# A change to a kernel

A Trainium2 kernel in raw Bass. Each change is traced through the code before it is run; then its result is given, and at the end why.

## The inputs

From the reference program:

~~~python
D_MODEL = 2048
BATCH = 1
SEQ = 256
DEPTH = 1
SGU_WIDTH = D_MODEL // 2
SGU_CHUNK = 128
SGU_GROUPS = 8
SGU_GROUP_DIM = SGU_WIDTH // SGU_GROUPS
HY_WIDTH = D_MODEL // 2
HY_ORDER = 2
HY_SHORT = 3
HY_EMB = 33
HY_BANDS = (HY_EMB - 1) // 2
HY_FILTER_HIDDEN = 64
HY_DIRS = 2
HY_DECAY_TARGET = 1e-2
HY_FAST_DECAY = 0.3
HY_SLOW_DECAY = 1.5
HY_FILTER_INIT_SCALE = 0.05
N_BRANCHES = 2
D_FF = 4 * D_MODEL
IN_WIDTH = 2 * SGU_WIDTH + (HY_ORDER + 1) * HY_WIDTH + N_BRANCHES * D_MODEL
N_MOD = 6
DEEPNORM_ALPHA = (2.0 * DEPTH) ** 0.25
DEEPNORM_BETA = (8.0 * DEPTH) ** -0.25
LN_EPS = 1e-5
DEPTH_2 = 2
PLE_DIM = 256
POOL_EXPAND = 2
E_POOL = POOL_EXPAND * D_MODEL
POOL_WINDOWS = (2, 4, 8, 16)
N_POOL_GROUPS = len(POOL_WINDOWS)
G_POOL = E_POOL // N_POOL_GROUPS
N_HEADS = D_MODEL // 128
Q_RANK = 512
KV_RANK = 512
NOPE_DIM = 128
ROPE_DIM = 64
V_DIM = 128
QK_DIM = NOPE_DIM + ROPE_DIM
E_MLA = N_HEADS * V_DIM
ROPE_THETA = 10000.0
Q_BLOCK = 128
NEG_INF = -1e30
def setup_inputs(seed=0):
    out = dict(first_inputs(seed))
    for name, value in second_inputs(seed + 1).items():
        if name != "x":
            out[name + "_2"] = value
    return out
def setup_inputs(seed=0):
    import zlib
    import numpy as np
    out = dict(_drawn_inputs(seed))
    spreads = {}
    factors = {'b_ada': 4.589,
     'b_in': 8.0,
     'sgu_ln_g': 8.0,
     'sgu_ln_b': 8.0,
     'sgu_b': 8.0,
     'hy_conv_b': 8.0,
     'hy_w1': 5.372,
     'hy_b1': 8.0,
     'hy_w2': 4.528,
     'hy_b2': 8.0,
     'hy_freq': 8.0,
     'hy_w3': 4.513,
     'b_o': 4.278,
     'b_m1': 8.0,
     'b_m2': 3.976,
     'post_norm_2': 2.74,
     'pool_scale_2': 3.306,
     'mla_q_norm_2': 5.577,
     'mla_kv_norm_2': 3.804,
     'ple_norm_2': 23.172}
    for name, (base, spread) in spreads.items():
        noise = np.random.default_rng([zlib.crc32(name.encode()), seed]).standard_normal(out[name].shape)
        drawn = base * np.exp(spread * noise) if base else spread * noise
        out[name] = __import__('jax').numpy.asarray(drawn.astype(out[name].dtype))
    for name, factor in factors.items():
        out[name] = (out[name] * factor).astype(out[name].dtype)
    return out
~~~

## The kernel

This version passes the check below. Parts that the changes do not touch are left out, as marked.

~~~python
from contextlib import ExitStack
import math
import numpy as np
import concourse.bass as bass
from concourse import mybir
from concourse.alu_op_type import AluOpType as ALU
F32 = mybir.dt.float32
F32R = mybir.dt.float32r
I32 = mybir.dt.int32
ACT = mybir.ActivationFunctionType
AX = mybir.AxisListType
ds = bass.ds
P = 128
S = 256
D = 2048
KT = D // P
W1 = D // 2
FF = 4 * D
CH = 512
# ... lines 20 to 26 left out
NOPE, ROPE, VD = 128, 64, 128
# ... lines 28 to 30 left out
HID = 64
# ... lines 32 to 38 left out
def tables():
# ... lines 40 to 43 left out
    dft = np.stack([cos_tf, -sin_tf, (cos_tf / S).T, (-sin_tf / S).T])
# ... lines 45 to 49 left out
    deltas = np.abs(np.linspace(math.log(1e-2) / 1.5, math.log(1e-2) / 0.3, W1))[None, :]
    window = np.exp(-lin * deltas)
# ... lines 52 to 57 left out
    freq = (10000.0 ** (-np.arange(0, ROPE, 2, dtype=np.float32) / ROPE))[None, :]
    return {
        "k_dft": dft.astype(f32), "k_feats": feats.astype(f32), "k_window": window.astype(f32),
        "k_pool": pool.astype(f32), "k_freq": freq.astype(f32), "k_ident": np.eye(P, dtype=f32),
# ... lines 62 to 64 left out
STREAM = [
    ("first", 1, [("aaaaaawwaa", "")] * 4),
# ... lines 67 to 76 left out
class Stage:
    def __init__(self, kinds, first, rounds, chunks):
        self.first, self.rounds, self.chunks = first, rounds, chunks
# ... lines 80 to 93 left out
    def load(self, i, j):
        return self._line(lambda r: self.first + r * self.length + j, i)
    def before(self, kind, i, j):
        return self._line(lambda r: self.kinds[:self.first + r * self.length + j].count(kind), i)
    def slot(self, j):
        return (self.first + j) % SLOTS
    def landed(self, i, j):
        def parts(n):
            return sum(2 if m < FIRST_LOADS and self.kinds[m] == "a" else 1 for m in range(n % SLOTS, n + 1, SLOTS))
        return self._line(lambda r: 16 * parts(self.first + r * self.length + j), i)
    def freed(self, kind, i, j):
        return self._line(lambda r: self.kinds[:max(self.first + r * self.length + j - SLOTS + 1, 0)].count(kind),
                          i, at_least=True)
    def half(self, i, j):
        return self._line(lambda r: 2 * self.kinds[:self.first + r * self.length + j].count("w"), i)
    def half_slot(self, j, half):
        return (2 * self.kinds[:self.first + j].count("w") + half) % SLOTS
def stages():
    out, kinds = {}, "".join("".join(f + r for f, r in chunks) * n for _, n, chunks in STREAM)
    first = 0
    for name, rounds, chunks in STREAM:
        out[name] = Stage(kinds, first, rounds, chunks)
        first += rounds * out[name].length
# ... lines 117 to 129 left out
def block_kernel(nc, a, out):
    ctx = ExitStack()
    ST = stages()
    def sem(name):
        return ctx.enter_context(nc.semaphore(name))
    ctx.enter_context(nc.sbuf_tensor("slab", [P, 207 * KB // 4], F32))
    def at(name, kb, shape, dt=F32):
        return nc.alloc_sbuf_tensor_at(name, [P, *shape], dt, offset=16512 + int(kb * KB))
    raw = [at(f"raw{i}", 8 * i, [UNIT]) for i in range(SLOTS)]
    w_hi = [at(f"w_hi{i}", 32 + 4 * i, [HALF], F32R) for i in range(SLOTS)]
    w_lo = [at(f"w_lo{i}", 48 + 4 * i, [HALF], F32R) for i in range(SLOTS)]
    res = at("res", 64, [2, D])
    x_hi = at("x_hi", 80, [KT, S], F32R)
    xT = at("xT", 80, [KT, S])
    x_lo = at("x_lo", 96, [KT, S], F32R)
    ya_hi = at("ya_hi", 148, [W1 // P, S], F32R)
    ya_lo = at("ya_lo", 156, [W1 // P, S], F32R)
    acc = [at("ada_acc0", 112, [D]), at("ada_acc1", 120, [D])]
    group_acc = [at(f"group_acc{i}", 112 + 4 * i, [2 * CH]) for i in range(2)]
    dft = at("dft", 128, [4, 2, S])
# ... lines 150 to 155 stand in the diff
    hid_arg = at("hid_arg", 166, [S])
    hid_n = at("hid_n", 167, [S])
    sgu_raw = at("sgu_raw", 168, [8, P])
    h_dif = at("h_dif", 172, [2, CH])
    h_sum = at("h_sum", 176, [2, CH])
    spec_out = [at("spec_out0", 180, [4, CH]), at("spec_out1", 64, [4, CH])]
    vu = at("vu", 140, [2, 2, W1])
    sgu_g = at("sgu_g", 156, [W1])
    sgu_b = at("sgu_b", 160, [W1])
    z_fm = [at(f"z_fm{i}", 176 + 4 * i, [4, S]) for i in range(2)]
    hy = [at(f"hy{i}", 64 + 100 * i, [3, 4, S]) for i in range(2)]
    hy_r = [at(f"hy_r{i}", 64 + 100 * i, [3, 4, S], F32R) for i in range(2)]
    hy_tm = at("hy_tm", 76, [2, CH])
    spec = at("spec", 136, [4, CH])
    prod_re = at("prod_re", 144, [2, CH])
    gate_out = [at("gate_out0", 184, [2, CH]), at("gate_out1", 176, [2, CH])]
    gate_in = [at("gate_in0", 136, [2, 2, CH]), at("gate_in1", 180, [2, 2, CH])]
# ... lines 173 to 241 left out
    freq = at("freq", 189, [ROPE // 2])
# ... lines 243 to 255 left out
    COL = dict(pool_scale=0, q_norm=32, kv_norm=36, sgu_b=40, c=48, ln1_g=64, ln1_b=80, b1=96, b2=97, freq=98, skip=100)
    CONV = dict(z=0, w=24, b=96)
    ps = ctx.enter_context(nc.psum_tensor("ps", [P, 8, CH], F32))
    fm_ps = [ps[:, 4 + 2 * g:6 + 2 * g, :].rearrange("p a (b s) -> p (a b) s", s=S) for g in range(2)]
    xT_ps = [ps[:, 2 + 4 * g:4 + 4 * g, :].rearrange("p a (b s) -> p (a b) s", s=S) for g in range(2)]
    spec_dram = nc.dram_tensor("spec_dram", [2, 2, P, 4 * CH], F32).ap()
    gate_dram = nc.dram_tensor("gate_dram", [S, 2 * D], F32).ap()
    raw_full = [sem(f"raw_full{i}") for i in range(SLOTS)]
    hi_split = sem("hi_split")
    lo_split = sem("lo_split")
    first_done = sem("first_done")
    half_used = sem("half_used")
    ada_added = sem("ada_added")
    acc_zeroed = sem("acc_zeroed")
    acc_ready = [sem(f"acc_ready{i}") for i in range(2)]
    ada_summed = sem("ada_summed")
    mod_ready = sem("mod_ready")
    pair_empty = sem("pair_empty")
    fm_full = sem("fm_full")
    fm_empty = sem("fm_empty")
    fm_hi = sem("fm_hi")
# ... lines 277 to 282 stand in the diff
    vectors_out = sem("vectors_out")
    sgu_wT_out = sem("sgu_wT_out")
    setup_tr = sem("setup_tr")
    rows_zeroed = sem("rows_zeroed")
    ones_set = sem("ones_set")
    c_sig = sem("c_sig")
    cond_ready = sem("cond_ready")
    hid_mm = sem("hid_mm")
    hid_red = sem("hid_red")
# ... lines 292 to 298 stand in the diff
    group_summed = sem("group_summed")
    mod_group = sem("mod_group")
    h_scaled = sem("h_scaled")
    h_hi = sem("h_hi")
    h_lo = sem("h_lo")
    spec_mm = sem("spec_mm")
    spec_copied = sem("spec_copied")
    spec_stored = [sem(f"spec_stored{i}") for i in range(2)]
    bias_full = [sem(f"bias_full{i}") for i in range(2)]
    gelu_done = sem("gelu_done")
    sgu_consts = sem("sgu_consts")
    v_step = sem("v_step")
    s_step = sem("s_step")
    g_step = sem("g_step")
    var_ready = sem("var_ready")
    std_ready = sem("std_ready")
# ... lines 315 to 384 left out
    N_VECTORS = 20
    ADA_COLS = [0, 1, 3, 2, 4, 5]
    ADA_ACC = [0, 1, 1, 0, 1, 0]
    ADA_NTH = [0, 0, 1, 1, 2, 2]
    IN_COLS = ([W1, W1 + CH, 0, CH] + [2 * W1 + W1 * part_n + CH * b for b in range(2) for part_n in range(3)] +
               [5 * W1 + CH * n for n in range(8)])
# ... lines 391 to 409 left out
    def cols(c):
        return slice(c * CH, (c + 1) * CH)
# ... lines 412 to 419 left out
    def _(sync):
# ... lines 421 to 440 left out
        def by_chunk(w, q, col, kts=4, width=CH):
            return w.rearrange("(k p) n -> p k n", p=P)[:, kts * q:kts * (q + 1), ds(col, width)]
        w_ada = a["w_ada"][0].rearrange("(k p) n -> p k n", p=P)
        def ada(n, block_n):
            col = ADA_COLS[block_n] * D
            return w_ada[:, ds(n, 1), col:col + D]
        def load_bias(n, col):
# ... lines 448 to 450 left out
            sync.dma_start(bias_bc[slot][:], a["b_in"][0, col:col + CH].partition_broadcast(P)) \
# ... lines 452 to 455 left out
        st = ST["first"]
# ... lines 457 to 527 left out
        def chunks(st, w, col):
            per = KT // 4
            rounds(sync, st, lambda i: [load(st, i, j, by_chunk(w, j % per, i * (2 * CH) + (j // per) * CH + col))
# ... lines 531 to 573 left out
            sync.dma_start(rows_out[:, t, cols(3)], res[:, t, cols(3)]).then_inc(out_stored, 16)
        sync.wait_ge(out_stored, 80)
    @block.gpsimd
    def _(pool):
        steps = [0]
        def then(ins):
            steps[0] += 1
            ins.then_inc(g_step, 1)
            pool.wait_ge(g_step, steps[0])
        nc.gpsimd.memset(rows_b[:], 0.0).then_inc(rows_zeroed, 1)
        nc.gpsimd.memset(ones[:], 1.0).then_inc(ones_set, 1)
        nc.gpsimd.memset(ones_m[:], 1.0).then_inc(ones_set, 1)
        nc.gpsimd.memset(eps[:, 0:1], RMS_EPS).then_inc(ones_set, 1)
        nc.gpsimd.memset(eps[:, 1:2], LN_EPS).then_inc(ones_set, 1)
        def start_acc(b):
            buf = acc[ADA_ACC[b]]
            nc.gpsimd.memset(buf[:], 0.0).then_inc(acc_zeroed, 1)
# ... lines 591 to 598 stand in the diff
            (sgu_raw[:], a["sgu_w"][0].rearrange("g q p -> q g p")),
# ... lines 600 to 606 stand in the diff
        start_acc(3)
        def load_spec(n):
            b, o = n // 2, n % 2
            pool.dma_start(spec[:].rearrange("p a n -> p (a n)"), spec_dram[o, b]).then_inc(spec_in, 16)
        for slot in range(2):
            pool.wait_ge(spec_stored[slot], 32)
        pool.wait_ge(fm_full, 6)
        load_spec(0)
        pool.wait_ge(mod_ready, 1)
        start_acc(4)
        pool.wait_ge(hy_i, 1)
        load_spec(1)
        pool.wait_ge(fm_full, 7)
        load_spec(2)
        pool.wait_ge(hy_i, 2)
        load_spec(3)
        for i in range(4):
# ... lines 624 to 638 left out
        pool.dma_start(bias_o[:], a["b_o"][0].partition_broadcast(P)).then_inc(bias_o_in, 16)
# ... lines 640 to 644 left out
        def load_ln(c):
            for n, name in enumerate(("ln1_g", "ln1_b", "b_m2")):
                pool.dma_start(lnp[c % 2][:, n], a[name][0, cols(c)].partition_broadcast(P)).then_inc(ln_in[c % 2], 16)
# ... lines 648 to 655 left out
        pool.dma_start(ln2_g[:], a["ln2_g"][0].partition_broadcast(P)).then_inc(ln2_in, 16)
        pool.dma_start(ln2_b[:], a["ln2_b"][0].partition_broadcast(P)).then_inc(ln2_in, 16)
# ... lines 658 to 663 left out
        pool.dma_start(post_g[0][:], a["post_norm_2"][0].partition_broadcast(P)).then_inc(post_in[0], 16)
# ... lines 665 to 670 left out
        pool.dma_start(post_g[1][:], a["post_norm_2"][1].partition_broadcast(P)).then_inc(post_in[1], 16)
    @block.tensor
    def _(pe):
        mm = nc.tensor.matmul
        def products(st, i, j, half, kt, hi, lo, banks, first, last, tiles=(0, 1)):
            slot = st.half_slot(j, half)
            pe.wait_ge(lo_split, st.half(i, j) + half + 1)
            for c in range(2):
                wh, wl = (w[slot][:, c * CH:(c + 1) * CH] for w in (w_hi, w_lo))
                k = kt + c if isinstance(kt, int) else kt[0]
                start, stop = (first and c == 0, last and c == 1) if isinstance(kt, int) else (first, last)
                for t in tiles:
# ... lines 683 to 685 left out
                    mm(bank, xh, wl, start=start, stop=False)
                    mm(bank, xh, wh, start=False, stop=False)
                    ins = mm(bank, xl, wh, start=False, stop=stop)
# ... lines 689 to 742 left out
        def chunk_fm(st, i, c, m):
# ... lines 744 to 746 left out
            for kind in "".join(st.chunks[c]):
                if kind == "w":
                    for half in range(2):
                        slot = st.half_slot(j, half)
                        pe.wait_ge(lo_split, st.half(i, j) + half + 1)
                        for e in range(2):
                            k = kt + e
                            for ct in range(4):
                                wh, wl = (w[slot][:, e * CH + ct * P:e * CH + (ct + 1) * P] for w in (w_hi, w_lo))
                                to = ps[:, 2 * (m % 2) + ct // 2, ct % 2 * S:(ct % 2 + 1) * S]
                                mm(to, wl, x_hi[:, k, :], start=k == 0 and ct % 2 == 0, stop=False,
                                   skip_group_check=True)
                                mm(to, wh, x_hi[:, k, :], start=False, stop=False, skip_group_check=True)
                                ins = mm(to, wh, x_lo[:, k, :], start=False, stop=k == KT - 1,
# ... lines 761 to 764 left out
        def turn(g, src, q, slot=None):
# ... lines 766 to 777 left out
                    ins = nc.tensor.transpose(fm_ps[g % 2][:, k, t * P:(t + 1) * P],
                                              q_tm[:, t, 4 * q + k, 0:VD], ident[:])
            ins.then_inc(fm_full, 1)
        def ada_sum(b, bank):
            pe.wait_ge(ada_added, 16 * (b + 1))
            for k in range(KT):
                ins = mm(ps[:, bank, k:k + 1], acc[ADA_ACC[b]][:, k * P:(k + 1) * P], ones[:, 0:1],
                         start=True, stop=True)
            ins.then_inc(ada_summed, 1)
        pe.wait_ge(ident_in, 16)
        pe.wait_ge(c_in, 16)
        nc.tensor.transpose(ps[:, 4, 0:KT], c_rows[0:KT, :], ident[0:KT, 0:KT]).then_inc(c_turned, 1)
        pe.wait_ge(vectors_in, 16 * N_VECTORS)
        nc.tensor.transpose(ps[:, 5, 0:P], rows_a[:], ident[:])
        nc.tensor.transpose(ps[:, 5, P:2 * P], rows_b[:], ident[:])
        nc.tensor.transpose(ps[:, 5, 3 * P:3 * P + 120], rows_c[0:120, :], ident[0:120, 0:120])
# ... lines 794 to 801 stand in the diff
            for k in range(4):
                for t in range(2):
                    ins = nc.tensor.transpose(xT_ps[q % 2][:, k, t * P:(t + 1) * P],
                                              res[:, t, (4 * q + k) * P:(4 * q + k + 1) * P], ident[:])
            ins.then_inc(fm_full, 1)
# ... lines 807 to 842 stand in the diff
            ins.then_inc(group_summed, 1)
# ... lines 844 to 849 stand in the diff
                pe.wait_ge(sgu_wT_out, 1)
# ... lines 851 to 858 stand in the diff
                    products(st, 0, 10 * q + 6 + c, half, 4 * q + 2 * half, x_hi, x_lo, pair(c),
                             q == 0 and half == 0, q == 3 and half == 1)
        st = ST["in_vu"]
        chunk(st, 0, 0, 2, 2, x_hi, x_lo)
        chunk(st, 0, 1, 3, 3, x_hi, x_lo)
        st = ST["in_h"]
        for i in range(2):
            for c in range(2):
                chunk_fm(st, i, c, 4 + 2 * i + c)
        pe.wait_ge(vn_ready, 2)
        for t in range(2):
            for g in range(8):
                ins = mm(ps[:, 4 + 2 * t + g // 4, (g % 4) * P:(g % 4 + 1) * P], sgu_wT[:, g],
                         vu[:, 0, t, g * P:(g + 1) * P], start=True, stop=True)
            ins.then_inc(sgu_mm, 1)
        st = ST["in_h2"]
# ... lines 875 to 894 left out
        def forward(n):
# ... lines 896 to 900 left out
            for m in range(2):
                for f in range(2):
                    for t in range(2):
                        ins = mm(ps[:, 4 + 2 * m + f, :], dft[:, m, t, f * P:(f + 1) * P], hy_tm[:, t, :],
                                 start=t == 0, stop=t == 1)
            ins.then_inc(hy_f, 1)
        def inverse(n):
            pe.wait_ge(hy_prod, n + 1)
            for ct in range(4):
                for m, part in enumerate((prod_re[:], spec[:, 2:4])):
                    for f in range(2):
                        ins = mm(ps[:, 4 + ct // 2, ct % 2 * S:(ct % 2 + 1) * S], part[:, f, ct * P:(ct + 1) * P],
                                 dft[:, 2 + m, f, :], start=m + f == 0, stop=m + f == 2)
# ... lines 914 to 926 left out
        for i in range(4):
            chunk(st, 0, 2 * i, i * 2 + 18, 0, ya_hi, ya_lo, W1 // P)
            if i == 0:
                pe.wait_ge(fm_lo, 8)
            if i == 1:
                pe.wait_ge(ada_added, 16 * 4)
                pe.wait_ge(fm_empty, 8)
                for n in range(4):
                    ins = mm(ps[:, 4 + n, :], ones_m[:], acc[0][:, n * CH:(n + 1) * CH], start=True, stop=True)
                ins.then_inc(ada_summed, 1)
            chunk(st, 0, 2 * i + 1, i * 2 + 19, 1, yb(1), yb(2), W1 // P)
# ... lines 938 to 985 left out
        for n in range(4):
            ins = mm(ps[:, 4 + n, :], ones_m[:], acc[0][:, n * CH:(n + 1) * CH], start=True, stop=True)
# ... lines 988 to 995 left out
        def pool_turn(g, n_group, c):
# ... lines 997 to 999 left out
            for k in range(4):
                f = slice(k * P, (k + 1) * P)
                m = pool_m[:, ds(n_group, 1)].rearrange("p a t s -> p (a t) s")
                mm(fm_ps[slot][:, k, 0:P], u[:, 0, f], m[:, 0, 0:P], start=True, stop=True)
                mm(fm_ps[slot][:, k, P:S], u[:, 0, f], m[:, 0, P:S], start=True, stop=False)
                ins = mm(fm_ps[slot][:, k, P:S], u[:, 1, f], m[:, 1, P:S], start=False, stop=True)
# ... lines 1006 to 1042 left out
        for layer in range(2):
# ... lines 1044 to 1076 left out
        for half in range(2):
            pe.wait_ge(lo_split, st.half(0, 0) + half + 1)
            slot = st.half_slot(0, half)
            for q in range(8):
# ... lines 1081 to 1083 left out
                mm(bank, wl, x_hi[:, k, :], start=k == 0, stop=False)
                mm(bank, wh, x_hi[:, k, :], start=False, stop=False)
                ins = mm(bank, wh, x_lo[:, k, :], start=False, stop=k == KT - 1)
# ... lines 1087 to 1119 left out
        def head_score(h):
# ... lines 1121 to 1125 left out
            for t in range(2):
                keys = slice(0, (t + 1) * P)
                bank = ps[:, 5, t * P:(2 * t + 1) * P]
                mm(bank, qk[:, 0, t * P:(t + 1) * P], qk[:, 1, keys], start=True, stop=False)
                ins = mm(bank, qp[:, t * P:(t + 1) * P], k_peT[:, keys], start=False, stop=True)
# ... lines 1131 to 1138 left out
        def head_value(h):
# ... lines 1140 to 1146 left out
            mm(ps[:, 7, 0:P], pt[:, 0], v[:, 0], start=True, stop=True)
            mm(ps[:, 7, P:2 * P], pt[:, 1], v[:, 0], start=True, stop=False)
            mm(ps[:, 7, P:2 * P], pt[:, 2], v[:, 1], start=False, stop=True).then_inc(o_mm, 1)
# ... lines 1150 to 1181 left out
        def o_operand(rest, first):
            return lambda k: first[:, k] if k < 4 else rest[:, k]
# ... lines 1184 to 1201 left out
    def _(act):
# ... lines 1203 to 1210 left out
        def round_half(st, i, j, half):
# ... lines 1212 to 1217 left out
            nc.scalar.copy(by_ktile(st, w_hi[st.half_slot(j, half)][:, 0:n]), raw_half(st, j, half)).then_inc(hi_split, 1)
# ... lines 1219 to 1228 left out
        def run(st, i, hook, before=None, tail=None):
# ... lines 1230 to 1248 left out
        def group_read(g, s, read):
# ... lines 1250 to 1254 left out
            if read is None:
                ins = nc.scalar.copy(y[:], ps_g)
# ... lines 1257 to 1260 left out
        def group_round(g, s, hi):
            act.wait_ge(fm_empty, g + 1)
            nc.scalar.copy(hi, y_fm[s % 2][:]).then_inc(fm_hi, 1)
        def direct(g, hi, scale=None, slot=None):
            act.wait_ge(fm_full, g + 1)
            bank = fm_ps[g % 2 if slot is None else slot]
            if scale is None:
                ins = nc.scalar.copy(hi, bank)
# ... lines 1269 to 1272 left out
        def direct_affine(g, q, scale, bias):
# ... lines 1274 to 1280 left out
            nc.scalar.copy(x_hi[:, 4 * q + 2:4 * q + 4], y_fm[q % 2][:, 2:4]).then_inc(direct_hi, 1)
# ... lines 1282 to 1290 left out
        soon = [
            (feats[0:EMB, :], a["k_feats"], hidden_in), (w1[0:EMB, :], a["hy_w1"][0], hidden_in),
            (w2[0:HID, :], a["hy_w2"][0], hidden_in), (rows_b[96:97, 0:HID], a["hy_b1"], vectors_in),
            (rows_b[97:98, 0:HID], a["hy_b2"], vectors_in), (rows_b[98:99, 0:HID], a["hy_freq"], vectors_in),
        ]
        vectors = [
            (rows_a[0:64, :], rows("b_m1")), (rows_a[64:96, :], rows("pre_norm_2")),
            (rows_a[96:128, :], rows("ple_norm_2")), (pos_i[0:2, :], rows("positions_2")),
            (rows_b[0:32, :], rows("pool_scale_2")), (rows_b[32:36, :], rows("mla_q_norm_2")),
            (rows_b[36:40, :], rows("mla_kv_norm_2")), (rows_b[40:48, :], a["sgu_b"][0]),
            (rows_b[64:80, :], rows("ln1_g")), (rows_b[80:96, :], rows("ln1_b")),
            (rows_b[100:116, :], a["hy_skip"][0].rearrange("o (k p) -> (o k) p", p=P)),
            (rows_c[0:24, :], rows("b_in")[2 * W1 // P:5 * W1 // P]),
            (rows_c[24:96, :], a["hy_conv_w"][0].rearrange("j (k p) -> (j k) p", p=P)),
            (rows_c[96:120, :], rows("hy_conv_b")),
            (rows_d[0:16, :], rows("ln2_g")), (rows_d[16:32, :], rows("ln2_b")), (rows_d[32:64, :], rows("b_ada")[0:2 * KT]),
        ]
        assert len(vectors) + 3 == N_VECTORS
        act.dma_start(ident[:], a["k_ident"]).then_inc(ident_in, 16)
        act.wait_ge(rows_zeroed, 1)
        for dst, src, done in soon:
            act.dma_start(dst, src).then_inc(done, 16)
        act.wait_ge(ones_set, 1)
# ... lines 1314 to 1339 stand in the diff
                part = slice(2 * half, 2 * half + 2)
                nc.scalar.copy(x_hi[:, 4 * q + 2 * half:4 * q + 2 * half + 2], y_fm[q % 2][:, part]) \
                    .then_inc(fm_hi if half else h_hi, 1)
        st = ST["first"]
# ... lines 1344 to 1351 stand in the diff
                               ps[:, 4:6, :].rearrange("p a n -> p (a n)")).then_inc(sgu_wT_out, 1)
        def gelu(n):
            act.wait_ge(pair_empty, n + 1)
            part = vu[:, n // 2, :, (n % 2) * CH:(n % 2 + 1) * CH]
            nc.scalar.activation(part, part, ACT.Gelu).then_inc(gelu_done, 1)
        run_at(ST["in_vu"], 0, {2: lambda: gelu(0), 6: lambda: gelu(1), 14: lambda: gelu(2)})
        def conv_column(name, n, ct, tap=0):
            col = CONV[name] + 24 * tap + n % 3 * (W1 // P) + n // 3 * 4 + ct
            return fm_c[:, col:col + 1]
        def conv_center(n):
            act.wait_ge(half_used, chunk_end(ST["in_h"], n // 2, n % 2) if n < 4 else chunk_end(ST["in_h2"], 0, n - 4))
            act.wait_ge(pair_empty, 4 + n)
            if n >= 2:
                act.wait_ge(conv_done, n - 1)
            if n == 0:
                act.wait_ge(fm_full, 4)
                for slot in range(2):
                    act.wait_ge(spec_stored[slot], 32)
# ... lines 1370 to 1411 left out
        def signal_copy(n):
            act.wait_ge(tm_full, n + 1)
            nc.scalar.copy(hy_tm[:], ps[:, 6:8, :]).then_inc(tm_ready, 1)
        def yb_round(b):
            act.wait_ge(hy_gated, 2 * b + 2)
            nc.scalar.copy(hy_r[b][:, 1], hy[b][:, 0]).then_inc(fm_hi, 1)
# ... lines 1418 to 1422 left out
        def mix_hook(_, c):
# ... lines 1424 to 1427 left out
            elif c == 3:
                act.wait_ge(ada_summed, 2)
                act.wait_ge(mod_ready, 1)
                nc.scalar.copy(acc[0][:], ps[:, 4:8, :].rearrange("p a n -> p (a n)")).then_inc(mod_ready, 1)
# ... lines 1432 to 1467 left out
        def ff_round(c, u):
            if c == 0:
                act.wait_ge(ff_ready, u + 1)
            nc.scalar.copy(x_hi[:, 4 * (u % 4):4 * (u % 4) + 4], ff[:, 4 * u:4 * u + 4]).then_inc(fm_hi, 1)
# ... lines 1472 to 1479 left out
        def gate2_copy():
            act.wait_ge(ada_summed, 4)
            nc.scalar.copy(acc[0][:], ps[:, 4:8, :].rearrange("p a n -> p (a n)")).then_inc(g2_ready, 1)
# ... lines 1483 to 1548 left out
        def proj_copy(layer, n):
# ... lines 1550 to 1553 left out
            nc.scalar.copy(proj[layer][:, :, cols(n)], ps[:, 2 * (m % 2):2 * (m % 2) + 2, :]).then_inc(pair_empty, 1)
# ... lines 1555 to 1559 left out
        def gate_sigmoid(layer, c, tiles=(0, 1)):
# ... lines 1561 to 1603 left out
        def rope_sines():
            act.wait_ge(angles, 1)
            for table in (rope_cos, rope_sin):
                nc.scalar.activation(table[:], table[:], ACT.Sin).then_inc(sines, 1)
# ... lines 1608 to 1610 left out
        def latent_root(which):
# ... lines 1612 to 1616 left out
            part = slice(2 * which, 2 * which + 2)
# ... lines 1618 to 1636 left out
        def latent_out(st, n, m, to):
            act.wait_ge(half_used, chunk_end(st, 0, n))
            nc.scalar.copy(to[:, :, cols(n)], ps[:, 2 * (m % 2):2 * (m % 2) + 2, :]).then_inc(pair_empty, 1)
# ... lines 1640 to 1647 left out
        def head_turned(h):
# ... lines 1649 to 1651 left out
            nc.scalar.copy(qk_fm[h % 2][:].rearrange("p a s -> p (a s)"), ps[:, 4, :]).then_inc(qk_out, 1)
        def head_exp(h):
# ... lines 1654 to 1656 left out
            for t in range(2):
                blocks = slice(t, 2 * t + 1)
# ... lines 1659 to 1661 left out
        def head_probT(h):
# ... lines 1663 to 1665 left out
            nc.scalar.copy(probT[h % 2][:].rearrange("p b k -> p (b k)"), ps[:, 6, 0:3 * P]) \
# ... lines 1667 to 1711 left out
    def _(dve):
        steps = [0]
        tt, tsc, stt = nc.vector.tensor_tensor, nc.vector.tensor_scalar, nc.vector.scalar_tensor_tensor
# ... lines 1715 to 1718 left out
        def rest_unit(st, i, j):
            for half in range(2):
                rest_half(st, i, j, half)
        def rest_half(st, i, j, half):
# ... lines 1723 to 1725 left out
            tt(by_ktile(st, w_lo[slot][:, 0:n]), raw_half(st, j, half),
               by_ktile(st, w_hi[slot][:, 0:n].bitcast(F32)), ALU.subtract).then_inc(lo_split, 1)
# ... lines 1728 to 1741 left out
        def add_ada(st, i, j, block_n, kk):
# ... lines 1743 to 1749 left out
            stt(out=buf[:], in0=raw[st.slot(j)][:], scalar=cond[:, ds(kk, 1)], in1=buf[:], op0=ALU.mult,
                op1=ALU.add).then_inc(ada_added, 1)
        def run(st, i, hook, ada=None, before=None, tail=None):
# ... lines 1753 to 1755 left out
            for c, (front, rest) in enumerate(st.chunks):
                for n, kind in enumerate(front + rest):
                    if n == len(front):
                        hook(i, c)
                    if kind == "w":
                        rest_unit(st, i, j)
# ... lines 1762 to 1770 left out
        def direct_rest(g, d, hi, lo, scale=None):
            dve.wait_ge(direct_hi, d + 1)
            bank = fm_ps[g % 2]
            if scale is None:
                ins = tt(lo, bank, hi.bitcast(F32), ALU.subtract)
            else:
                for k in range(4):
                    ins = stt(out=lo[:, k], in0=bank[:, k], scalar=scale[:, k:k + 1], in1=hi[:, k].bitcast(F32),
                              op0=ALU.mult, op1=ALU.subtract)
            ins.then_inc(fm_empty, 1)
        def group_rest(s, hi, lo):
            dve.wait_ge(fm_hi, s + 1)
            tt(lo, y_fm[s % 2][:], hi.bitcast(F32), ALU.subtract).then_inc(fm_lo, 1)
# ... lines 1784 to 1786 left out
        def vectors_turned():
            dve.wait_ge(vectors_in, 16 * N_VECTORS)
# ... lines 1789 to 1795 left out
            tsc(fm_e[:, 1], ps[:, 5, 296 + KT:328], 1.0, None, ALU.add)
            nc.vector.tensor_copy(fm_b[:], ps[:, 5, P:2 * P]).then_inc(vectors_out, 1)
            dve.wait_ge(vectors_out, 1)
        def sine_arg(buf, n, k):
            then(tsc(n, buf, INV_2PI, MAGIC, ALU.mult, ALU.add))
            then(tsc(n, n, MAGIC, None, ALU.subtract))
            for c in TWO_PI:
                then(stt(out=buf, in0=n, scalar=-c, in1=buf, op0=ALU.mult, op1=ALU.add))
            return tsc(buf, buf, SIN_MAX, -SIN_MAX, ALU.min, ALU.max)
        def hidden(layer):
            dve.wait_ge(hid_mm, layer + 1)
            bias = fm_b[0:HID, COL["b1"] + layer:COL["b1"] + layer + 1]
            freq = fm_b[0:HID, COL["freq"]:COL["freq"] + 1]
            then(tsc(hid_arg[0:HID, :], ps[0:HID, 0, 0:S], bias, freq, ALU.add, ALU.mult))
            sine_arg(hid_arg[0:HID, :], hid_n[0:HID, :], layer).then_inc(hid_red, 1)
        def filter_part(it, d):
            dve.wait_ge(filt_mm, 2 * it + d + 1)
# ... lines 1813 to 1824 stand in the diff
            then(tsc(rope_cos[:], rope_sin[:], math.pi / 2, None, ALU.add))
            sine_arg(rope_cos[:], ang_n[:], 0).then_inc(angles, 1)
        def add_first(q, u):
            st, j = ST["first"], 10 * q + (u if u < 6 else u + 2)
            dve.wait_ge(raw_full[st.slot(j)], st.landed(0, j))
            if u:
                dve.wait_ge(ada_added, 8 * q + u)
            elif q >= 2:
                dve.wait_ge(group_summed, q - 1)
            buf = group_acc[q % 2]
            for e in range(2):
                part = raw[st.slot(j)][:, e * 2 * CH:(e + 1) * 2 * CH]
                gain = cond[:, 2 * u + e:2 * u + e + 1]
                if u + e == 0:
                    ins = tsc(buf[:], part, gain, None, ALU.mult)
                else:
                    ins = stt(out=buf[:], in0=part, scalar=gain, in1=buf[:], op0=ALU.mult, op1=ALU.add)
# ... lines 1842 to 1844 left out
        def group_scale(q):
            dve.wait_ge(group_summed, q + 1)
            part = slice(4 * q, 4 * q + 4)
            tt(mod[:, 0:2, part], ps[:, 4, 0:8].rearrange("p (b k) -> p b k", b=2), fm_e[:, :, part], ALU.add) \
                .then_inc(mod_group, 1)
            dve.wait_ge(mod_group, q + 1)
            dve.wait_ge(fm_empty, q + 1)
            if q >= 2:
                dve.wait_ge(fm_lo, q - 1)
            for k in range(4):
                n = 4 * q + k
                ins = tsc(y_fm[q % 2][:, k], xT[:, n], mod[:, 1, n:n + 1], mod[:, 0, n:n + 1],
                          ALU.mult, ALU.add)
                if k % 2:
                    ins.then_inc(h_scaled, 1)
        def group_lo(q):
            for half in range(2):
                dve.wait_ge(fm_hi if half else h_hi, q + 1)
# ... lines 1863 to 1869 stand in the diff
                if q == 0:
                    EARLY.get(u, lambda: None)()
                elif u == 0:
# ... lines 1873 to 1882 stand in the diff
        group_lo(3)
        def out_of_pair(done, m, out_):
            dve.wait_ge(half_used, done)
            if m == 10:
                dve.wait_ge(pair_empty, 10)
            dve.wait_ge(bias_full[m % 2], 16 * ((m if m < 4 else m - 6) // 2 + 1))
            bias = bias_bc[m % 2][:].unsqueeze(1).to_broadcast([P, 2, CH])
            tt(out_, ps[:, 2 * (m % 2):2 * (m % 2) + 2, :], bias, ALU.add).then_inc(pair_empty, 1)
        def vu_out(m):
            done = ST["first"].half(0, 36 + m) + 2 if m < 2 else chunk_end(ST["in_vu"], 0, m - 2)
            out_of_pair(done, m, vu[:, m // 2, :, (m % 2) * CH:(m % 2 + 1) * CH])
        def conv_sides(n):
            dve.wait_ge(z_fm_ready, n + 1)
            z, to = z_fm[n % 2], hy[n // 3]
            col = n % 3 * (W1 // P) + n // 3 * 4
            for tap in (0, 2):
                for ct in range(4):
                    o, i = to[:, n % 3, ct], z[:, ct]
                    o, i = (o[:, 1:S], i[:, 0:S - 1]) if tap == 0 else (o[:, 0:S - 1], i[:, 1:S])
                    w = CONV["w"] + 24 * tap + col + ct
                    ins = stt(out=o, in0=i, scalar=fm_c[:, w:w + 1], in1=o, op0=ALU.mult, op1=ALU.add)
# ... lines 1904 to 1916 left out
        def sgu_norm():
            dve.wait_ge(gelu_done, 2)
            for t in range(2):
                moments(vu[:, 0], W1, t)
            tsc(rstd[:, 0], mv[:, :, 1], LN_EPS, None, ALU.add).then_inc(var_ready, 1)
        def sgu_norm2():
# ... lines 1923 to 1925 left out
            for t in range(2):
                v = vu[:, 0, t]
                then(tsc(v, v, mv[:, t, 0:1], rstd[:, 1, t:t + 1], ALU.subtract, ALU.mult))
                then(tt(v, v, sgu_g[:], ALU.mult))
                tt(v, v, sgu_b[:], ALU.add).then_inc(vn_ready, 1)
# ... lines 1931 to 1943 left out
        def sgu_gate():
            dve.wait_ge(gelu_done, 4)
            for t in range(2):
                dve.wait_ge(sgu_mm, t + 1)
                for g in range(8):
                    u = vu[:, 1, t, g * P:(g + 1) * P]
                    ins = stt(out=u, in0=ps[:, 4 + 2 * t + g // 4, (g % 4) * P:(g % 4 + 1) * P],
                              scalar=fm_b[:, COL["sgu_b"] + g:COL["sgu_b"] + g + 1], in1=u, op0=ALU.add, op1=ALU.mult)
# ... lines 1952 to 1957 left out
        def multiply(n):
# ... lines 1959 to 1964 left out
            tt(prod_re[:], prod_re[:], hy_tm[:], ALU.subtract)
            then(tt(k_im, re, k_im, ALU.mult))
            then(tt(hy_tm[:], im, k_re, ALU.mult))
            tt(k_im, k_im, hy_tm[:], ALU.add).then_inc(hy_prod, 1)
        def regate(n):
# ... lines 1970 to 1975 left out
            for ct in range(4):
                y, col = hy[b][:, 0, ct], COL["skip"] + 8 * o + 4 * b + ct
                ins = stt(out=y, in0=y, scalar=fm_b[:, col:col + 1], in1=ps[:, 4 + ct // 2, ct % 2 * S:(ct % 2 + 1) * S],
                          op0=ALU.mult, op1=ALU.add)
# ... lines 1980 to 1985 left out
        def yb_rest(b):
            dve.wait_ge(fm_hi, 7 + b)
            tt(hy_r[b][:, 2], hy[b][:, 0], hy_r[b][:, 1].bitcast(F32), ALU.subtract).then_inc(fm_lo, 1)
# ... lines 1989 to 2009 left out
        def mix_out(i, branch):
# ... lines 2011 to 2018 left out
            else:
                tt(mix_b[:], banks, gate_in[n][:, 1], ALU.mult).then_inc(pair_empty, 1)
                dve.wait_ge(pair_empty, 18 + 2 * i + 2)
                tt(mixed[n][:], mixed[n][:], mix_b[:], ALU.add).then_inc(mix_ready, 1)
# ... lines 2023 to 2039 left out
        def branch_add(which, st, c, tiles=(0, 1)):
            part = slice(tiles[0], tiles[-1] + 1)
# ... lines 2042 to 2051 left out
            then(tt(res[:, part, cols(c)], res[:, part, cols(c)], tmp[:, part], ALU.add))
# ... lines 2053 to 2060 left out
        def o_prepare(c):
# ... lines 2062 to 2066 left out
            then(stt(out=res[:, :, cols(c)], in0=res[:, :, cols(c)], scalar=ALPHA, in1=wide(bias_o[:, cols(c)]),
                     op0=ALU.mult, op1=ALU.add))
# ... lines 2069 to 2083 left out
        def normalize(q):
            for t in range(2):
                part = res[:, t, cols(q)]
                ins = tsc(part, part, mv[:, t, 0:1], rstd[:, 1, t:t + 1], ALU.subtract, ALU.mult)
            ins.then_inc(normed_ready, 1)
        def affine_rest(g, q, d, scale, bias):
            dve.wait_ge(fm_full, g + 1)
            y = y_fm[q % 2]
            def scaled(k):
                n = 4 * q + k
                return tsc(y[:, k], fm_ps[g % 2][:, k], scale[:, n:n + 1], bias[:, n:n + 1], ALU.mult, ALU.add)
# ... lines 2095 to 2099 left out
            for k in (0, 2):
                dve.wait_ge(direct_hi, d + 2 * q + 1 + k // 2)
                part = slice(4 * q + k, 4 * q + k + 2)
                ins = tt(x_lo[:, part], y[:, k:k + 2], x_hi[:, part].bitcast(F32), ALU.subtract)
            ins.then_inc(fm_empty, 1)
        def copy_pair(st, i, c, slot, to, free=None):
# ... lines 2106 to 2123 left out
        def first_norm():
# ... lines 2125 to 2127 left out
            tsc(mod[:, 3], ps[:, 6, 0:KT], 1.0, None, ALU.add).then_inc(mod_ready, 1)
# ... lines 2129 to 2131 left out
            then(tt(mod[:, 5], mod[:, 5], mod[:, 2], ALU.add))
# ... lines 2133 to 2150 left out
        def ff_rest(c, u):
            dve.wait_ge(fm_hi, 9 + 16 * c + u)
            s = 4 * (u % 4)
            tt(x_lo[:, s:s + 4], ff[:, 4 * u:4 * u + 4], x_hi[:, s:s + 4].bitcast(F32), ALU.subtract).then_inc(fm_lo, 1)
# ... lines 2155 to 2163 left out
        def ff_prepare(c):
# ... lines 2165 to 2170 left out
            then(stt(out=shift, in0=shift, scalar=ALPHA, in1=bias, op0=ALU.mult, op1=ALU.add))
            then(stt(out=part, in0=part, scalar=ALPHA, in1=wide(gain), op0=ALU.mult, op1=ALU.mult))
            tt(part, part, wide(shift), ALU.add).then_inc(prep_done, 1)
# ... lines 2174 to 2194 left out
        def pool_u_out(n):
# ... lines 2196 to 2198 left out
            for t in range(2):
                ins = tsc(u_stage[n % 2][:, t], pair_bank(n, t), rms[:, RMS_X2, 2, t:t + 1], None, ALU.mult)
# ... lines 2201 to 2214 left out
        def x2_out(c):
            if c == 0:
                dve.wait_ge(ln2_in, 32)
            for n in (c, c + 1):
# ... lines 2219 to 2221 left out
                tt(part, part, wide(ln2_b[:, cols(n)]), ALU.add).then_inc(res_ready, 1)
# ... lines 2223 to 2291 left out
        def add_mixer(layer, c):
            dve.wait_ge(pair_empty, M_MIXER[layer] + c + 1)
            for t in range(2):
                ins = stt(out=res[:, t, cols(c)], in0=mix_out_tm[layer][:, t, cols(c)],
                          scalar=rms[:, RMS_OUT[layer], 2, t:t + 1], in1=res[:, t, cols(c)], op0=ALU.mult, op1=ALU.add)
# ... lines 2297 to 2304 left out
        def gate_add(layer, c, tiles=(0, 1)):
            dve.wait_ge(pair_empty, M_GATE[layer] + c + 1 + (tiles == (1,)))
            part = slice(tiles[0], tiles[-1] + 1)
            gated = gate_sig_tm[c % 2][:, part]
            then(tt(gated, gated, proj[layer][:, part, cols(c)], ALU.mult))
            tt(res[:, part, cols(c)], res[:, part, cols(c)], gated, ALU.add).then_inc(res_ready, 1)
# ... lines 2311 to 2346 left out
        def latent_norm(which):
            dve.wait_ge(lat_sq, 1 + which)
            part = slice(2 * which, 2 * which + 2)
            then(nc.vector.reciprocal(lat_ss[:, 2, part], lat_ss[:, 1, part]))
            for t in range(2):
                ins = tsc(lat[:, t, which], lat[:, t, which], lat_ss[:, 2, 2 * which + t:2 * which + t + 1], None, ALU.mult)
            ins.then_inc(lat_ready, 1)
        def latent_in(which):
            dve.wait_ge(half_used, chunk_end(ST["mla_in"], 0, which))
            for t in range(2):
                ins = tsc(lat[:, t, which], pair_bank(which, t), rms[:, RMS_H2, 2, t:t + 1], None, ALU.mult)
# ... lines 2358 to 2379 left out
        def rotate(x1, x2, cos, sin, scratch, done=None):
# ... lines 2381 to 2383 left out
            tt(x1, scratch(0), scratch(1), ALU.subtract)
            ins = tt(x2, scratch(2), scratch(3), ALU.add)
# ... lines 2386 to 2397 left out
        def w_uq_hook(i, c):
# ... lines 2399 to 2401 left out
            if c == 2:
                direct_rest(62, DIRECT["kv"], kv_hi[:], kv_lo[:], fm_b[:, COL["kv_norm"]:COL["kv_norm"] + 4])
                dve.wait_ge(k_pe_turned, 1)
                for t in range(2):
                    ins = tsc(k_pe[:, t], ps[:, 7, S + t * ROPE:S + (t + 1) * ROPE], rms[:, RMS_H2, 2, t:t + 1], None,
# ... lines 2407 to 2433 left out
        def head_scores(h):
# ... lines 2435 to 2437 left out
            then(stt(out=score[h % 2][:].rearrange("p b k -> p (b k)"), in0=ps[:, 5, 0:3 * P],
                     scalar=SM_SCALE, in1=mask[:].rearrange("p b k -> p (b k)"), op0=ALU.mult, op1=ALU.add))
# ... lines 2440 to 2442 left out
            tsc(sm_max[:, h % 4], sm_max[:, h % 4], -1.0, None, ALU.mult).then_inc(score_ready, 1)
        def head_out(h):
            dve.wait_ge(o_mm, h + 1)
            then(nc.vector.reciprocal(sm_inv[:, h % 4], sm_sum[:, h % 4]))
            for t in range(2):
                ins = tsc(q_tm[:, t, h, 0:VD], ps[:, 7, t * P:(t + 1) * P], sm_inv[:, h % 4, t:t + 1], None, ALU.mult)
# ... lines 2449 to 2503 left out
~~~

## The check

Each version is built for the chip and then run in the instruction-level simulator with its race detector on. The run must end, and the outputs must be finite and agree with the reference within bounds. A version can fail by a data race, a semaphore race, a deadlock, NaN or inf, wrong values, a read of memory that it has not written, or a refusal by the build. The simulator fills memory that was never written with NaN and refuses most reads of bytes that still belong to an earlier tile.

## Change 1, to the kernel above

~~~diff
--- before.py
+++ after.py
@@ -150,6 +150,7 @@
     sgu_wT = at("sgu_wT", 136, [8, P])
     window = at("window", 140, [2, W1])
     w3 = at("w3", 148, [4 * W1])
+    w3_sum = at("w3_sum", 120, [2 * W1])
     feats = at("feats", 164, [S])
     w1 = at("w1", 165, [HID])
     w2 = at("w2", 165.25, [HID])
@@ -277,6 +278,7 @@
     fm_lo = sem("fm_lo")
     vectors_in = sem("vectors_in")
     hidden_in = sem("hidden_in")
+    w3_in = sem("w3_in")
     matrices_in = sem("matrices_in")
     sgu_turned = sem("sgu_turned")
     x_loaded = sem("x_loaded")
@@ -292,7 +294,7 @@
     hid_sin = sem("hid_sin")
     filt_mm = sem("filt_mm")
     filt_win = sem("filt_win")
-    hid_neg = sem("hid_neg")
+    w3_ready = sem("w3_ready")
     c_in = sem("c_in")
     ident_in = sem("ident_in")
     c_turned = sem("c_turned")
@@ -591,8 +593,8 @@
             pool.wait_ge(acc_zeroed, b - 1)
             col = ADA_COLS[b] * D
             pool.dma_start(buf[0:1, :], a["b_ada"][:, col:col + D]).then_inc(acc_ready[ADA_ACC[b]], 16)
+        pool.wait_ge(vectors_in, 16 * N_VECTORS)
         pool.dma_start(res[:], a["x"][0].rearrange("(t p) n -> p t n", p=P)).then_inc(x_loaded, 16)
-        start_acc(2)
         matrices = [
             (window[:], a["k_window"].rearrange("(t p) n -> p t n", p=P)),
             (dft[:], a["k_dft"].rearrange("m (t p) n -> p m t n", p=P)),
@@ -600,7 +602,8 @@
         ]
         for dst, src in matrices:
             pool.dma_start(dst, src).then_inc(matrices_in, 16)
-        pool.wait_ge(spec_mm, 8)
+        pool.wait_ge(filt_mm, 8)
+        start_acc(2)
         pool.dma_start(sgu_g[:], a["sgu_ln_g"][0].partition_broadcast(P)).then_inc(sgu_consts, 16)
         pool.dma_start(sgu_b[:], a["sgu_ln_b"][0].partition_broadcast(P)).then_inc(sgu_consts, 16)
         pool.wait_ge(group_summed, 4)
@@ -794,8 +797,10 @@
         nc.tensor.transpose(ps[:, 5, 264:328], rows_d[0:64, :], ident[0:64, 0:64])
         pe.wait_ge(pos_ready, 1)
         nc.tensor.transpose(ps[:, 5, 2 * P:2 * P + 2], pos_f[0:2, :], ident[0:2, 0:2]).then_inc(setup_tr, 1)
-        pe.wait_ge(hidden_in, 80)
+        pe.wait_ge(hidden_in, 48)
         mm(ps[0:HID, 0, 0:S], w1[0:EMB, :], feats[0:EMB, :], start=True, stop=True).then_inc(hid_mm, 1)
+        pe.wait_ge(hid_sin, 1)
+        mm(ps[0:HID, 0, 0:S], w2[0:HID, :], hid_arg[0:HID, :], start=True, stop=True).then_inc(hid_mm, 1)
         def turn_x(q):
             if q >= 2:
                 pe.wait_ge(fm_empty, q - 1)
@@ -807,36 +812,31 @@
         pe.wait_ge(x_loaded, 16)
         for q in range(4):
             turn_x(q)
-        pe.wait_ge(hid_sin, 1)
-        mm(ps[0:HID, 0, 0:S], w2[0:HID, :], hid_arg[0:HID, :], start=True, stop=True).then_inc(hid_mm, 1)
         pe.wait_ge(hid_sin, 2)
         pe.wait_ge(vectors_out, 1)
         pe.wait_ge(cond_ready, 1)
-        pe.wait_ge(hid_neg, 1)
+        pe.wait_ge(w3_ready, 2)
         pe.wait_ge(fm_empty, 4)
         pe.wait_ge(ones_set, 2)
         pe.wait_ge(matrices_in, 48)
         def filter_product(it, d):
             o, c = it // 2, it % 2
-            if it + d:
-                pe.wait_ge(filt_win, 2 * it + d)
+            if it:
+                pe.wait_ge(spec_copied, 2 * it - 1 + d)
             for t in range(2):
-                fwd, bwd = (w3[0:HID, (2 * e + o) * W1 + c * CH:(2 * e + o) * W1 + (c + 1) * CH] for e in range(2))
-                part = slice(t * P, (t + 1) * P)
-                mm(ps[:, 4 + t, :], hid_arg[0:HID, part], fwd, start=True, stop=False)
-                ins = mm(ps[:, 4 + t, :], (hid_n if d else hid_arg)[0:HID, part], bwd, start=False, stop=True)
+                col = o * W1 + c * CH
+                part = w3[0:HID, 2 * W1 + col:2 * W1 + col + CH] if d else w3_sum[0:HID, col:col + CH]
+                ins = mm(ps[:, 4 + 2 * d + t, :], hid_arg[0:HID, t * P:(t + 1) * P], part, start=True, stop=True)
             ins.then_inc(filt_mm, 1)
         def spectrum(it, m):
             pe.wait_ge(filt_win, 2 * it + m + 1)
-            if it + m:
-                pe.wait_ge(spec_copied, 2 * it + m)
             for f in range(2):
                 for t in range(2):
-                    ins = mm(ps[:, 6 + f, :], dft[:, m, t, f * P:(f + 1) * P], (h_sum, h_dif)[m][:, t, :],
+                    ins = mm(ps[:, 4 + 2 * m + f, :], dft[:, m, t, f * P:(f + 1) * P], (h_sum, h_dif)[m][:, t, :],
                              start=t == 0, stop=t == 1)
             ins.then_inc(spec_mm, 1)
         def group_sum(q):
-            pe.wait_ge(filt_win, 2 * q + 2)
+            pe.wait_ge(spec_copied, 2 * q + 1)
             pe.wait_ge(ada_added, 8 * (q + 1))
             for n in range(8):
                 ins = mm(ps[:, 4, n:n + 1], group_acc[q % 2][:, n * P:(n + 1) * P], ones[:, 0:1], start=True, stop=True)
@@ -844,6 +844,7 @@
         st = ST["first"]
         for q in range(4):
             if q == 1:
+                pe.wait_ge(mod_group, 1)
                 for g in range(8):
                     ins = nc.tensor.transpose(ps[:, 4 + g // 4, (g % 4) * P:(g % 4 + 1) * P], sgu_raw[:, g], ident[:])
                 ins.then_inc(sgu_turned, 1)
@@ -851,8 +852,8 @@
             filter_product(q, 0)
             filter_product(q, 1)
             spectrum(q, 0)
+            group_sum(q)
             spectrum(q, 1)
-            group_sum(q)
             for c in range(2):
                 for half in range(2):
                     pe.wait_ge(fm_lo if half else h_lo, q + 1)
@@ -1314,26 +1315,26 @@
         nc.scalar.activation(warm[:], ones[:], ACT.Sigmoid)
         act.wait_ge(c_turned, 1)
         nc.scalar.activation(sig_c[:], ps[:, 4, 0:KT], ACT.Sigmoid).then_inc(c_sig, 1)
-        act.dma_start(w3[0:HID, :], a["hy_w3"][0]).then_inc(hidden_in, 16)
-        act.dma_start(freq[:], a["k_freq"][0].partition_broadcast(P)).then_inc(hidden_in, 16)
         for dst, src in vectors:
             act.dma_start(dst, src).then_inc(vectors_in, 16)
+        act.dma_start(w3[0:HID, :], a["hy_w3"][0]).then_inc(w3_in, 16)
+        act.dma_start(freq[:], a["k_freq"][0].partition_broadcast(P)).then_inc(w3_in, 16)
+        for layer in range(2):
+            act.wait_ge(hid_red, layer + 1)
+            nc.scalar.activation(hid_arg[0:HID, :], hid_arg[0:HID, :], ACT.Sin).then_inc(hid_sin, 1)
         for q in range(4):
             act.wait_ge(fm_full, q + 1)
             nc.scalar.copy(xT[:, 4 * q:4 * q + 4, :], xT_ps[q % 2]).then_inc(fm_empty, 1)
-        for layer in range(2):
-            act.wait_ge(hid_red, layer + 1)
-            nc.scalar.activation(hid_arg[0:HID, :], hid_arg[0:HID, :], ACT.Sin).then_inc(hid_sin, 1)
-        def spectrum_out(it):
+        def spectrum_out(it, m):
             slot = 1 - it % 2
-            for m in range(2):
-                act.wait_ge(spec_mm, 2 * it + m + 1)
-                if it >= 2 and m == 0:
-                    act.wait_ge(spec_stored[slot], 16)
-                nc.scalar.copy(spec_out[slot][:, 2 * m:2 * m + 2], ps[:, 6:8, :]).then_inc(spec_copied, 1)
-            act.wait_ge(spec_copied, 2 * it + 2)
-            act.dma_start(spec_dram[it // 2, it % 2], spec_out[slot][:].rearrange("p a n -> p (a n)")) \
-                .then_inc(spec_stored[slot], 16)
+            act.wait_ge(spec_mm, 2 * it + m + 1)
+            if it >= 2 and m == 0:
+                act.wait_ge(spec_stored[slot], 16)
+            nc.scalar.copy(spec_out[slot][:, 2 * m:2 * m + 2], ps[:, 4 + 2 * m:6 + 2 * m, :]).then_inc(spec_copied, 1)
+            if m:
+                act.wait_ge(spec_copied, 2 * it + 2)
+                act.dma_start(spec_dram[it // 2, it % 2], spec_out[slot][:].rearrange("p a n -> p (a n)")) \
+                    .then_inc(spec_stored[slot], 16)
         def group_hi(q):
             for half in range(2):
                 act.wait_ge(h_scaled, 2 * q + half + 1)
@@ -1344,8 +1345,9 @@
         for q in range(4):
             for c in range(2):
                 round_unit(st, 0, 10 * q + 6 + c)
-            spectrum_out(q)
+            spectrum_out(q, 0)
             group_hi(q)
+            spectrum_out(q, 1)
             if q == 0:
                 act.wait_ge(sgu_turned, 1)
                 nc.scalar.copy(sgu_wT[:].rearrange("p g q -> p (g q)"),
@@ -1813,12 +1815,14 @@
             if it:
                 dve.wait_ge(spec_mm, 2 * it + d - 1)
             c = it % 2
-            tt((h_sum, h_dif)[d][:], ps[:, 4:6, :], window[:, :, c * CH:(c + 1) * CH], ALU.mult).then_inc(filt_win, 1)
-        def negate_hidden():
-            dve.wait_ge(hid_sin, 2)
-            tsc(hid_n[0:HID, :], hid_arg[0:HID, :], -1.0, None, ALU.mult).then_inc(hid_neg, 1)
+            tt((h_sum, h_dif)[d][:], ps[:, 4 + 2 * d:6 + 2 * d, :], window[:, :, c * CH:(c + 1) * CH], ALU.mult).then_inc(filt_win, 1)
+        def filter_weights():
+            dve.wait_ge(w3_in, 32)
+            fwd, bwd = w3[0:HID, 0:2 * W1], w3[0:HID, 2 * W1:4 * W1]
+            tt(w3_sum[0:HID, :], fwd, bwd, ALU.add).then_inc(w3_ready, 1)
+            dve.wait_ge(w3_ready, 1)
+            tt(bwd, fwd, bwd, ALU.subtract).then_inc(w3_ready, 1)
         def rope_angles():
-            dve.wait_ge(hidden_in, 80)
             for t in range(2):
                 then(tsc(rope_sin[:, t], freq[:], pos[:, t:t + 1], None, ALU.mult))
             then(sine_arg(rope_sin[:], ang_n[:], 0))
@@ -1863,7 +1867,7 @@
                 part = slice(4 * q + 2 * half, 4 * q + 2 * half + 2)
                 tt(x_lo[:, part], y_fm[q % 2][:, 2 * half:2 * half + 2], x_hi[:, part].bitcast(F32), ALU.subtract) \
                     .then_inc(fm_lo if half else h_lo, 1)
-        EARLY = {1: vectors_turned, 2: lambda: hidden(0), 3: lambda: hidden(1), 4: negate_hidden}
+        EARLY = {2: vectors_turned, 3: lambda: hidden(0), 4: lambda: hidden(1), 5: filter_weights}
         for q in range(4):
             for u in range(6):
                 add_first(q, u)
@@ -1873,10 +1877,10 @@
                     group_scale(q - 1)
                 elif u == 1:
                     group_lo(q - 1)
-            filter_part(q, 0)
-            for c in range(2):
-                rest_unit(ST["first"], 0, 10 * q + 6 + c)
-            filter_part(q, 1)
+            rest_unit(ST["first"], 0, 10 * q + 6)
+            for d in range(2):
+                filter_part(q, d)
+            rest_unit(ST["first"], 0, 10 * q + 7)
             for u in (6, 7):
                 add_first(q, u)
         group_scale(3)
~~~

### Trace

**Step 1. Hunks in order.**
- Buffers: `w3_sum` is added at 120 KB, 8 KB long, on the bytes of `acc[1]`.
- Semaphores: `w3_in` and `w3_ready` are added and `hid_neg` is dropped.
- Pool: the x load waits for `vectors_in` 320. `start_acc(2)` moves behind `filt_mm` 8, which replaces `spec_mm` 8.
- PE setup: `hidden_in` falls from 80 to 48, and the second hidden matmul moves ahead of `turn_x`.
- PE filter: direction d and spectrum m both use banks 4+2d and 5+2d. Waits move to `spec_copied`, `group_sum` goes between the two spectra, and `mod_group` 1 guards the sgu transposes.
- ACT: w3 and freq load after the vectors, the sines run before the xT copies, and `spectrum_out` is split around `group_hi`.
- DVE: `filter_weights` replaces `negate_hidden`, the `EARLY` slots shift by one, and one `rest_unit` moves ahead of the filter parts.

**Step 2. Who owns 120 to 128 KB?** `group_acc` ends at 120. `w3_sum` needs 2048*4 = 8192 bytes, so it ends at 128, where `dft` begins. `ADA_ACC[2]` is 1, so `start_acc(2)` zeroes these bytes. Can that memset run before PE has read `w3_sum`? `filter_product` increments `filt_mm` twice per q. The last `w3_sum` read carries count 7 and the last `w3` read carries count 8. The Trainium skill's TensorE page says matmuls complete in program order, so `pool.wait_ge(filt_mm, 8)` covers all of them. The DVE writes are ordered before those reads by `pe.wait_ge(w3_ready, 2)`. The old code zeroed this region unguarded at the start, so no earlier tenant is displaced. Inside `start_acc`, `acc_zeroed` still counts 1 for b=2 and 2 for b=3.

**Step 3. `sgu_g` and `sgu_b` DMAs.** They land at 156 to 164 KB, over the upper half of `w3` (148 to 164). With the weaker wait, the spectra for it=3 may still run, but they read `dft`, `h_sum` and `h_dif`, none of which lies there. The wait on `filt_mm` 8 suffices.

**Step 4. Arithmetic.** Before, d=0 gave hid·fwd + hid·bwd, and d=1 gave hid·fwd − hid·bwd. Now `w3_sum` holds fwd+bwd and `w3[2*W1:]` holds fwd−bwd. For it=3, o=1 and c=1: col = 1024+512 = 1536, so the slices are 1536:2048 of `w3_sum` and 3584:4096 of `w3`. The old indices were 1536 and 3584, which agree. The in-place subtract overlaps exactly, element on element, and `dve.wait_ge(w3_ready, 1)` keeps it behind the first read of bwd. Both inputs start at partition 0, so the different-quadrant hazard does not arise.

**Step 5. Semaphore totals.** `hidden_in` has three printed loads (feats, w1, w2) = 48. `vectors_in` has 3 + 17 = 20 loads = 320. `w3_in` has two = 32, and DVE waits for the full 32, so no partial sum can satisfy it. `rope_angles` loses its own wait for freq. No call to it appears in the printed q loop; a call after that loop follows `filter_weights` on DVE, which waited for `w3_in` 32. The call line itself is left out.

**Step 6. Setup deadlock?** PE waits `hid_sin` 1 before `turn_x`. The chain is `hid_mm` 1, then `hidden(0)` on DVE at u=3, `hid_red` 1, and the ACT sine. ACT reaches the sine after DMA issues only. DVE reaches u=3 through `add_first(0,0..3)`, which use the four raw slots, and `vectors_turned` at u=2, whose transposes precede on PE. `hidden(1)` waits `hid_mm` 2, which PE issues without x. ACT then copies xT, and `turn_x(2)` needs only `fm_empty` 1. Units 4 and 5 reuse slots 0 and 1, drained by u=0 and u=1. `filter_weights` at u=5 then gives PE its `w3_ready`. Pool's x load depends only on ACT's DMAs. The chain has no cycle.

**Step 7. Banks, it=0.** Banks 4 and 5 held the c transpose and the vectors; `cond_ready` and `vectors_out` are waited for. Banks 6 and 7 held xT groups; `fm_empty` 4 covers them. `filter_part(0,d)` reads 4+2d, and `spectrum(0,m)` overwrites the same banks after `filt_win` m+1. `group_sum(0)` writes bank 4 after `spec_copied` 1, when ACT has left banks 4 and 5.

**Step 8. Banks, it=1 and later.** `filter_product(1,0)` waits `spec_copied` 1 and `filter_product(1,1)` waits 2, which are the matching copies. Can bank 4 be overwritten while `group_scale` reads it? At q=1, `mod_group` 1 guards the transposes. At q=2, PE has already waited for `h_lo` 2 in the q=1 products; `group_lo(1)` follows `group_scale(1)`, so the read is over. At q=3, `h_lo` 3 does the same. The sgu transposes are copied out before PE passes `sgu_wT_out` 1.

**Step 9. Does the new ACT order lose a guard?** Formerly `h_lo` implied that both spectrum copies were done. Now `spectrum_out(3,1)` follows `group_hi(3)`, so banks 6 and 7 may still be being read while PE runs the q=3 products. Those products go to the pair banks and the printed `chunk` calls to the 2*(m%2) pairs, in 0 to 3. The next printed write to banks 6 and 7 is the sgu matmul, behind `vn_ready` 2. That requires `gelu_done` 2, and ACT runs gelu after `spectrum_out(3,1)`. This suspicion is answered by `dve.wait_ge(gelu_done, 2)`.

**Step 10. Cycle in the q loop?** ACT in `group_hi(q)` waits for `group_scale(q)`, which needs `group_sum(q)`. That needs `spec_copied` 2q+1, already given, and `ada_added` 8(q+1). DVE gets there through both filter parts, whose products PE issued earlier, and through rest units 6 and 7, which ACT rounded before `spectrum_out(q,0)`. `add_first(q+1,0)` uses slot 2 in q=0 (unit 10 over unit 6), and unit 6 is already split. For q=1, rounding waits for the q=0 products. Those need `group_lo(0)` at u=1, which DVE runs before reaching `rest_unit(16)`. Progress continues through q=3.

**Step 11. `h_sum`, `h_dif`, `spec_out`.** `filter_part(it,0)` waits `spec_mm` 2it−1 and d=1 waits 2it, the last readers of each buffer. A slot is rewritten at it=2 after `spec_stored` 16, and the store is issued only after both halves are copied. `spec_out[1]` overlies `res`, but ACT has passed `fm_full` 4 by then.

**Step 12. Weighing.** No fault survives in the printed lines. The riskiest new access is `w3_sum` on `acc[1]`, closed by `pool.wait_ge(filt_mm, 8)`; next is the late read of banks 6 and 7, closed through gelu. The residue is unseen lines, such as the call site of `rope_angles`. The forecast is that the check will be passed.

Verdict before the run: it passes the check (chance of passing: 88 in 100).

### Result

The version passed the check. It also gave the right result on a Trainium2 chip.

## Why change 1 passed

A near version failed with a data race:

~~~text
PsumBankConflict: PSUM bank conflict (core 0): DVE READ(ps) and the earlier PE WRITE(ps) both use PSUM bank 4, partitions 0-31, and nothing orders them: the earlier instruction is PE instruction #46 and engine DVE is only synchronized with PE instructions through #44.
Prior Instruction I-2129 :  PE Matmult out=[dt.float32@ps_set+2048:[[4096, 128], [1, 512]]] in=[dt.float32@h_sum_83_set+512:[[1024, 128], [1, 512]], dt.float32@dft_71_set+256:[[2048, 128], [1, 128]]] start_tensor_calc=False stop_tensor_calc=True tile_size=(128, 128) tile_position=(0, 0) 
[cut]
~~~

From that version to this one:

~~~diff
--- before.py
+++ after.py
@@ -1816,5 +1816,5 @@
                 dve.wait_ge(spec_mm, 2 * it + d - 1)
             c = it % 2
-            tt((h_sum, h_dif)[d][:], ps[:, 4:6, :], window[:, :, c * CH:(c + 1) * CH], ALU.mult).then_inc(filt_win, 1)
+            tt((h_sum, h_dif)[d][:], ps[:, 4 + 2 * d:6 + 2 * d, :], window[:, :, c * CH:(c + 1) * CH], ALU.mult).then_inc(filt_win, 1)
         def filter_weights():
             dve.wait_ge(w3_in, 32)
~~~

The easiest place to break is the hand-over of a PSUM pair between a filter product and the spectrum of the same index. `filter_product` writes direction d to banks 4+2d and 5+2d, and `spectrum(it, m)` overwrites 4+2m and 5+2m after only `filt_win` 2*it+m+1.

That wait protects a read only if `filter_part(it, d)` reads the pair that spectrum d overwrites. `ps[:, 4 + 2 * d:6 + 2 * d, :]` makes it so: d=0 leaves banks 4 and 5 before `filt_win` 1, and d=1 leaves 6 and 7 before `filt_win` 2.

The near version read `ps[:, 4:6, :]` for both d. Its message shows PE #46 writing bank 4 (offset 2048 = 4*512) from `h_sum` at +512: spectrum 0, f=0, t=1. The DVE read is that of `filter_part(0, 1)`: counted in the printed lines, PE #44 is the last matmul of `filter_product(0, 1)`, and this read has waited only for `filt_mm` 2, while PE may start spectrum 0 after `filt_win` 1.

The rule is the message's: two engines on one bank and partitions need an order. The PSUM page of the Trainium skill says the same per bank and quadrant. On later trips `pe.wait_ge(spec_copied, 2 * it - 1 + d)` holds the next filter product behind ACT's copy of the same pair; for bank 4 the waits of step 8 also cover the `group_scale` read. The passing version also has a chip result; no chip run of the near version is shown.

The trace in hindsight. The forecast was right. Step 7 decided it: `filter_part(0,d)` reads 4+2d, and the spectrum overwrites after `filt_win` m+1; step 8 carried it on. Step 12 ranked `w3_sum` riskiest, yet the near run broke at the pair in step 7.

Step 6 is false in "ACT reaches the sine after DMA issues only": `act.wait_ge(rows_zeroed, 1)`, `act.wait_ge(ones_set, 1)`, `act.wait_ge(c_turned, 1)` and sigmoid activations also precede it. These come from early Pool and PE work, so no cycle follows. Likewise "depends only on ACT's DMAs" omits `rows_zeroed`, Pool's own memset, on which those DMAs wait.

Step 5 left the `rope_angles` call open and step 9 used the unprinted body of `chunk`; the pass shows neither caused a detected fault in this run.

To carry over. When a change moves producers to new PSUM banks, check that each reader's slice moved with them, and that the semaphore which frees a pair is raised only once the read of that same pair is done.
